# A change to a kernel

A Trainium2 kernel in Tile. Each change is traced through the code before it is run; then its result is given, and at the end why.

## The inputs

From the reference program:

~~~python
D_MODEL = 1024
BATCH = 1
SEQ = 1024
DEPTH = 1
CHUNK = 128
GM_GROUPS = 8
GM_WIDTH = 512
GM_GROUP_DIM = GM_WIDTH // GM_GROUPS
N_HEADS = 8
N_KV_HEADS = 2
HEAD_DIM = 64
Q_PER_KV = N_HEADS // N_KV_HEADS
Q_WIDTH = N_HEADS * HEAD_DIM
KV_WIDTH = N_KV_HEADS * HEAD_DIM
WINDOW = 128
BLOCK = 128
N_BRANCH = 2
D_FF = ((-(-8 * D_MODEL // 3) + 255) // 256) * 256
IN_WIDTH = 2 * GM_WIDTH + Q_WIDTH + 2 * KV_WIDTH + N_BRANCH * D_MODEL
N_MOD = 6
EPS = 1e-6
NEG_INF = -1e30
kernel_name = "hybrid_gmlp_swa_alibi_adaln_encoder"
_drawn_inputs = setup_inputs
def setup_inputs(seed: int = 0) -> dict:
    key = jax.random.key(seed)
    ks = jax.random.split(key, 20)
    f32 = jnp.float32
    def nrm(k, shape, scale):
        return jax.random.normal(k, shape, f32) * scale
    def gain(k, shape):
        return 1.0 + 0.02 * jax.random.normal(k, shape, f32)
    L, D = DEPTH, D_MODEL
    return {
        "x": nrm(ks[0], (BATCH, SEQ, D), 1.0),
        "c": nrm(ks[1], (BATCH, D), 1.0),
        "w_ada": nrm(ks[2], (L, D, N_MOD * D), 0.5 * D ** -0.5),
        "b_ada": nrm(ks[3], (L, N_MOD * D), 0.02),
        "norm1_g": gain(ks[4], (L, D)),
        "w_in": nrm(ks[5], (L, D, IN_WIDTH), D ** -0.5),
        "gm_v_g": gain(ks[6], (L, GM_WIDTH)),
        "gm_w_s": nrm(ks[7], (L, GM_GROUPS, CHUNK, CHUNK), CHUNK ** -0.5),
        "gm_b_s": gain(ks[8], (L, GM_GROUPS, CHUNK)),
        "q_norm_g": gain(ks[9], (L, HEAD_DIM)),
        "k_norm_g": gain(ks[10], (L, HEAD_DIM)),
        "attn_sink": nrm(ks[11], (L, N_HEADS), 0.5),
        "w_a": nrm(ks[12], (L, GM_WIDTH, D), GM_WIDTH ** -0.5),
        "w_b": nrm(ks[13], (L, Q_WIDTH, D), Q_WIDTH ** -0.5),
        "w_o": nrm(ks[14], (L, D, D), D ** -0.5),
        "norm2_g": gain(ks[15], (L, D)),
        "w_ffn_in": nrm(ks[16], (L, D, 2 * D_FF), D ** -0.5),
        "w_ffn_out": nrm(ks[17], (L, D_FF, D), D_FF ** -0.5),
    }
def setup_inputs(seed=0):
    import zlib
    import numpy as np
    out = dict(_drawn_inputs(seed))
    spreads = {}
    factors = {'b_ada': 2.792,
     'norm1_g': 8.0,
     'gm_v_g': 8.0,
     'gm_b_s': 8.0,
     'q_norm_g': 8.0,
     'k_norm_g': 8.0,
     'attn_sink': 8.0,
     'norm2_g': 8.0}
    for name, (base, spread) in spreads.items():
        noise = np.random.default_rng([zlib.crc32(name.encode()), seed]).standard_normal(out[name].shape)
        drawn = base * np.exp(spread * noise) if base else spread * noise
        out[name] = __import__('jax').numpy.asarray(drawn.astype(out[name].dtype))
    for name, factor in factors.items():
        out[name] = (out[name] * factor).astype(out[name].dtype)
    return out
~~~

## The kernel

This version passes the check below. Parts that the changes do not touch are left out, as marked.

~~~python
from contextlib import ExitStack
import concourse.bass as bass
import concourse.tile as tile
from concourse import mybir
from concourse.masks import make_identity
from concourse._compat import with_exitstack
F32 = mybir.dt.float32
F32R = mybir.dt.float32r
BF16 = mybir.dt.bfloat16
AF = mybir.ActivationFunctionType
ALU = mybir.AluOpType
AX = mybir.AxisListType
PSUM = bass.MemoryType.PSUM
P = 128
D = 1024
S = 1024
KT = D // P
HALF = 512
NT = HALF // P
NB = S // P
GW = 512
GROUPS = 8
HD = 64
NH = 8
NKV = 2
QPK = NH // NKV
DFF = 2816
NF = DFF // P
EPS = 1e-6
NEG = -1e30
UNIT = 1024
FA, FB, FC = 2, 1, 4
# ... lines 33 to 56 left out
):
# ... lines 58 to 60 left out
        def __init__(self, eng):
            self.eng = eng
        def __getattr__(self, name):
            f = getattr(self.eng, name)
            def call(*args, **kw):
                ins = f(*args, **kw)
                if in_order[0]:
                    tc.keep_in_program_order(ins)
                return ins
            return call
    V, A, G, T = (Engine(e) for e in (nc.vector, nc.scalar, nc.gpsimd, nc.tensor))
    pool = lambda name, bufs=1, **kw: tc.tile_pool(name=name, bufs=bufs, **kw)
    const = ctx.enter_context(pool("const"))
    wpool = ctx.enter_context(pool("wpool", 3))
    hpool = ctx.enter_context(pool("hpool", 4))
    mid = ctx.enter_context(pool("mid", 8))
    t2 = ctx.enter_context(pool("t2", 4))
    small = ctx.enter_context(pool("small", 4))
    dram = ctx.enter_context(tc.tile_pool(name="dram", bufs=1, space=bass.MemoryType.DRAM))
# ... lines 80 to 83 left out
    def nm(s):
        n_names[0] += 1
        return f"{s}_{n_names[0]}"
    def mm_bank():
        return psum.tile([P, 512], F32, tag="mm", name=nm("mm"))
    def at_bank():
        return psum.tile([P, 512], F32, tag="at", name=nm("at"))
    def tmp(dt=F32):
        return t2.tile([P, 512], dt, tag="t2", name=nm("t2"))
    def stream(tag):
        return t2.tile([P, 512], F32, tag=tag, name=nm(tag), bufs=2)
    def midt(dt, shape):
        return mid.tile([P, 2048], dt, tag="mid", name=nm("mid")).rearrange(
            "p (a b) -> p a b", a=shape
        )
    def hid():
        return hpool.tile([P, 2048], F32R, tag="h", name=nm("h")).rearrange(
            "p (a b) -> p a b", a=4
        )
    jpools = []
    def jt(dt, shape):
        return jpools[0].tile([P, 2048], dt, tag="j", name=nm("j")).rearrange(
            "p (a b) -> p a b", a=shape
        )
    def sm(n, name):
        return small.tile([P, n], F32, tag=name, name=nm(name))
    def load(dst, src):
        tc.keep_in_program_order(nc.sync.dma_start(dst, src))
    def store(dst, src):
        nc.gpsimd.dma_start(dst, src)
    def after(ins, prev):
        if prev is not None:
            tc.add_manual_dep(
                ins.ins, prev.ins.name,
                mybir.DependencyInfo(mybir.DependencyClass.NoSync, mybir.DependencyReason.DATA),
                reason="issue order")
        return ins
    def raw_unit(src):
        r = wpool.tile([P, UNIT], F32, tag="raw", name=nm("raw"))
        load(r, src)
        return r
    def unit(src, eng=None, raw=None):
        r = raw if raw is not None else raw_unit(src)
        h = wpool.tile([P, UNIT], F32R, tag="wh", name=nm("wh"))
        l = wpool.tile([P, UNIT], F32R, tag="wl", name=nm("wl"))
        A.copy(h, r)
        (eng or V).tensor_tensor(l, r, h.bitcast(F32), op=ALU.subtract)
        return h, l
    def mm3(out, a, b, first, last):
        T.matmul(out, a[0], b[0], start=first, stop=False)
        T.matmul(out, a[0], b[1], start=False, stop=False)
        T.matmul(out, a[1], b[0], start=False, stop=last)
    ident = const.tile([P, P], F32, tag="ident", name="ident")
    make_identity(nc, ident)
    identr = const.tile([P, P], F32R, tag="identr", name="identr")
    V.tensor_copy(identr, ident)
    ones = const.tile([P, P], F32, tag="ones", name="ones")
    V.memset(ones, 1.0)
    zeros = const.tile([P, P], F32R, tag="zeros", name="zeros")
    V.tensor_scalar(zeros, ones, 0.0, None, op0=ALU.mult)
    nhalf = const.tile([P, 16], F32, tag="nhalf", name="nhalf")
    V.memset(nhalf, -0.5)
    epsc = const.tile([P, 1], F32, tag="epsc", name="epsc")
    V.memset(epsc, EPS)
    cc = const.tile([P, 72], F32, tag="cc", name="cc")
    bada, g1c, g2c, bsT = cc[:, :48], cc[:, 48:56], cc[:, 56:64], cc[:, 64:72]
    badap = const.tile([P, 48], F32, tag="badap", name="badap")
    def load_cond():
        crow = wpool.tile([P, UNIT], F32, tag="raw", name="crow")[0:1, :]
        load(crow, c.unsqueeze(0))
        load(cc, cols)
        return crow
    def silu_rows(crow):
        pcs = [at_bank() for _ in range(2)]
        for i, pc in enumerate(pcs):
            T.matmul(pc, ones[0:1, :], crow[:, i * 512 : (i + 1) * 512], start=True, stop=True)
        return pcs
    def silu_cond(pcs):
        for i, pc in enumerate(pcs):
            A.activation(silu_c[:, i * 512 : (i + 1) * 512], pc, AF.Silu)
    mod = const.tile([P, 48], F32, tag="mod", name="mod")
    acc_mod = const.tile([P, 48], F32, tag="acc_mod", name="acc_mod")
    SH1, SC1, GT1, SH2, SC2, GT2 = (8 * i for i in range(6))
    def ada_dot(r, col):
        V.scalar_tensor_tensor(
            out=r, in0=r, scalar=1.0, in1=silu_c, op0=ALU.mult, op1=ALU.mult,
            accum_out=acc_mod[:, col : col + 1],
        )
    def ada_end(col, gain=None):
        o = mod[:, col : col + 1]
        if gain is None:
            V.tensor_scalar(o, acc_mod[:, col : col + 1], bada[:, col : col + 1],
                            0.5 if GT1 <= col < SH2 else 1.0, op0=ALU.add, op1=ALU.mult)
        else:
            V.scalar_tensor_tensor(
                out=o, in0=acc_mod[:, col : col + 1], scalar=badap[:, col : col + 1],
                in1=gain, op0=ALU.add, op1=ALU.mult,
            )
    def ada_pair(k):
        r = midt(F32, 2)
        load(r.rearrange("p a b -> p (a b)"), w_ada1[k])
        return r
    x1d = dram.tile([D, S], F32, tag="x1d", name="x1d")
    NP = NF // 2
    wS = dram.tile([NP, P, 4 * HALF], F32, tag="wS", name="wS")
    tA = dram.tile([NP, P, 4 * HALF], F32, tag="tA", name="tA")
    tB = dram.tile([NP, P, 4 * HALF], F32, tag="tB", name="tB")
    rows_d = lambda n, name, w=HALF: dram.tile([n, P, w], F32, tag=name, name=name)
    x0d, x1sd, pd = rows_d(KT, "x0d"), rows_d(KT, "x1sd"), rows_d(KT, "pd", 2048)
    silu_d = dram.tile([P, D], F32, tag="silu_d", name="silu_d")
# ... lines 194 to 197 left out
    silu_c = cpool.tile([P, D], F32, tag="c", name="silu_c")
    rows = apool.tile([P, GW + 2 * HD + NH], F32, tag="rows", name="rows")
    vgain, gq, gk = rows[:, :GW], rows[:, GW : GW + HD], rows[:, GW + HD : GW + 2 * HD]
    sinkb = rows[:, GW + 2 * HD :]
    gqk = apool.tile([P, HD], F32, tag="gqk", name="gqk")
    nsink = apool.tile([P, NH], F32, tag="nsink", name="nsink")
    bias = apool.tile([P, NH, 384], BF16, tag="bias", name="bias")
    def attention_constants():
        load(rows, rowv.partition_broadcast(P))
        tc.keep_in_program_order(V.scalar_tensor_tensor(
            out=gqk, in0=gq, scalar=HD ** -0.5, in1=gk, op0=ALU.mult, op1=ALU.mult))
        V.tensor_scalar(nsink, sinkb, -1.0, None, op0=ALU.mult)
    def bias_base():
        d0, d1 = tmp()[:, :384], tmp()[:, :384]
        G.iota(d0, pattern=[[1, 384]], base=-P, channel_multiplier=-1,
               allow_small_or_imprecise_dtypes=True)
        V.tensor_scalar(d1, d0, -1.0, None, op0=ALU.mult)
        V.tensor_tensor(d0, d0, d1, op=ALU.max)
        V.tensor_scalar(d1, d0, float(P), NEG, op0=ALU.is_gt, op1=ALU.mult)
        return d0, d1
    def build_bias(d0, d1, heads):
        for h in heads:
            V.scalar_tensor_tensor(
                out=bias[:, h, :], in0=d0, scalar=-(2.0 ** -(h + 1)), in1=d1, op0=ALU.mult,
                op1=ALU.add,
            )
    kbuf = apool.tile([P, 2, NKV, 5 * P], F32R, tag="kbuf", name="kbuf")
    def open_bank(bank, one, zero):
        T.matmul(bank, zero, one.unsqueeze(1).to_broadcast([P, 4, P]), start=True, stop=False)
    def rstd(sums, n, r):
        ms = sm(5, "ms")
        V.tensor_scalar(ms[:, :n], sums, 1.0 / D, EPS, op0=ALU.mult, op1=ALU.add)
        G.tensor_tensor(r[:, :n], ms[:, :n], nhalf[:, :n], op=ALU.pow)
    def col_rstd(ss, n, r):
        pt = at_bank()
        for i in range(n):
            T.matmul(pt[:, i : i + 1], ss[:, i * P : (i + 1) * P], ones[:, 0:1], start=True, stop=True)
        rstd(pt[:, :n], n, r)
    def spread(r, n):
        bc = at_bank()
        for i in range(n):
            T.matmul(bc[:, i * P : (i + 1) * P], r[:, i : i + 1].to_broadcast([P, P]), ident,
                     start=True, stop=True)
        return bc[:, : n * P]
    def ss_tile():
        return small.tile([P, 640], F32, tag="ss", name=nm("ss"), bufs=1)
    rcol = [const.tile([P, 5], F32, tag=f"rcol{i}", name=f"rcol{i}") for i in range(4)]
    def sumsq(src, first, ss):
        if first:
            A.activation(ss, src, AF.Square)
        else:
            q = tmp()
            A.activation(q, src, AF.Square)
            V.tensor_tensor(ss, ss, q, op=ALU.add)
    def modulate(src, rb, k, sc, sh, hH, hL, dst):
        shift = mod[:, sh + k : sh + k + 1]
        V.scalar_tensor_tensor(out=dst, in0=src, scalar=mod[:, sc + k : sc + k + 1], in1=rb,
                               op0=ALU.mult, op1=ALU.mult)
        A.activation(hH, dst, AF.Identity, bias=shift)
        V.scalar_tensor_tensor(out=hL, in0=dst, scalar=shift, in1=hH.bitcast(F32),
                               op0=ALU.add, op1=ALU.subtract)
    def split(src, dh, dl, eng=None):
        A.copy(dh, src)
        (eng or V).tensor_tensor(dl, src, dh.bitcast(F32), op=ALU.subtract)
# ... lines 262 to 277 left out
    def v_tile(ps):
        vt = attp.tile([P, 2, P], F32R, tag="vt", name=nm("vt"), bufs=5)
        for h in range(NKV):
            split(ps[:, h * HD : (h + 1) * HD], vt[:, h, h * HD : (h + 1) * HD],
                  vt[:, h, (1 - h) * HD : (2 - h) * HD])
        return vt
    def k_scale(ps, r, kd):
        for h in range(NKV):
            V.scalar_tensor_tensor(
                out=kd[:, h, 0, :], in0=ps[:, h * HD : (h + 1) * HD], scalar=r[:, h : h + 1],
                in1=gqk, op0=ALU.mult, op1=ALU.mult,
            )
        V.tensor_copy(kd[:, :, 1, :], kd[:, :, 0, :])
    def k_transpose(i, kds):
        n = len(kds)
        pt = at_bank()
        for h in range(NKV):
            for a, kd in enumerate(kds):
                o = (h * n + a) * P
                T.transpose(pt[:, o : o + P], kd[:, h].rearrange("p a b -> p (a b)"), ident)
        src = pt[:, : NKV * n * P].rearrange("p (h t) -> p h t", h=NKV)
        cols = slice(i * P, (i + n) * P)
        A.copy(kbuf[:, 0, :, cols], src)
        V.tensor_tensor(kbuf[:, 1, :, cols], src, kbuf[:, 0, :, cols].bitcast(F32), op=ALU.subtract)
    def q_norm(q):
        qq = tmp()
        A.activation(qq, q, AF.Square)
        ms = sm(NH, "qms")
        V.tensor_reduce(out=ms, in_=qq.rearrange("p (h d) -> p h d", d=HD), axis=AX.X, op=ALU.add)
        V.tensor_scalar(ms, ms, 1.0 / HD, EPS, op0=ALU.mult, op1=ALU.add)
        r = sm(NH, "qrs")
        G.tensor_tensor(r, ms, nhalf[:, :NH], op=ALU.pow)
        return r
    def q_mult(q, r):
        q3 = q.rearrange("p (h d) -> p h d", d=HD)
        V.tensor_tensor(q3, q3, r.unsqueeze(2).to_broadcast([P, NH, HD]), op=ALU.mult)
    def q_split(q):
        q3 = q.rearrange("p (h d) -> p h d", d=HD)
        out = []
        for g in range(2):
            qg = q3[:, g * 4 : g * 4 + 4, :]
            qhl = attp.tile([P, 512], F32R, tag="pt", name=nm("qhl"), bufs=6)
            q4 = qhl.rearrange("p (h a d) -> p h a d", a=2, d=HD)
            split(qg, q4[:, :, 0, :], q4[:, :, 1, :])
            out.append(qhl)
        return out
    def q_transpose(qhls, qdst):
        for g, qhl in enumerate(qhls):
            pt = at_bank()
            for j in range(4):
                T.transpose(pt[:, j * P : (j + 1) * P].bitcast(F32R),
                            qhl[:, j * P : (j + 1) * P], identr)
            A.copy(qdst[:, g * 4 : g * 4 + 4, :], pt.rearrange("p (h t) -> p h t", t=P))
    def window(b, koff):
        lo = max(b - 1, 0)
        hi = min(b + 1, NB - 1)
        return lo - koff, hi - lo + 1, (lo - b + 1) * P
    act = [None]
    def scores(b, koff, kv, qs):
# ... lines 337 to 341 left out
        for j in range(QPK):
# ... lines 343 to 346 left out
            lb = attp.tile([P, 384], F32, tag="lb", name=nm("lb"), bufs=8)[:, :n]
# ... lines 348 to 353 left out
    def exps(lbs, nmx, es, kv):
        V.tensor_tensor(es, sinkb[:, kv * QPK : (kv + 1) * QPK], nmx, op=ALU.add)
        den = sm(QPK, "den")
        for j in range(QPK):
            act[0] = after(A.activation(lbs[j], lbs[j], AF.Exp, bias=nmx[:, j : j + 1], scale=-1.0,
                                        accum_out=den[:, j : j + 1]), act[0])
        act[0] = after(A.activation(es, es, AF.Exp), act[0])
        return den
    def normalise(lbs, es, den):
        V.tensor_tensor(den, den, es, op=ALU.add)
        V.reciprocal(den, den)
        for j in range(QPK):
            V.tensor_scalar(lbs[j], lbs[j], den[:, j : j + 1], None, op0=ALU.mult)
    def transposed(lbs):
        pts = []
        for c in range(0, lbs[0].shape[-1], P):
            pt = at_bank()
            for j in range(QPK):
                T.transpose(pt[:, j * P : (j + 1) * P], lbs[j][:, c : c + P], ident)
            pH = attp.tile([P, 512], F32R, tag="pt", name=nm("pH"), bufs=6)
            pL = attp.tile([P, 512], F32R, tag="pt", name=nm("pL"), bufs=6)
            split(pt, pH, pL)
            pts.append((pH, pL))
        return pts
# ... lines 378 to 392 left out
    EARLY = 6
    Q = HALF
    firsts, raw2 = {}, []
    def first_unit(i):
        r = raw_unit(w_gate[EARLY - 2 + i])
        h, l = (firsts[p][:, i * UNIT : (i + 1) * UNIT] for p in range(2))
        A.copy(h, r)
        V.tensor_tensor(l, r, h.bitcast(F32), op=ALU.subtract)
        return h, l
# ... lines 402 to 407 left out
    sums = []
    ada_queue = (
        [(GT1 + i, None) for i in range(8)]
        + [(SC2 + i, g2c[:, i : i + 1]) for i in range(8)]
# ... lines 412 to 415 left out
    def ada_load():
        if ada_queue:
            col, gain = ada_queue.pop(0)
            ada_ahead.append((col, gain, raw_unit(w_ada2[col - GT1])))
    def ada_next(more=True):
        if not ada_ahead:
            return
        col, gain, r = ada_ahead.pop(0)
        ada_dot(r, col)
        ada_end(col, gain)
        if more:
            ada_load()
    ada_halves = []
    def ada_half_load(tag="hs"):
        if ada_queue:
            col, gain = ada_queue.pop(0)
            t = [stream(tag) for _ in range(2)]
            for i in range(2):
                load(t[i], w_ada2[col - GT1][:, i * 512 : (i + 1) * 512])
            ada_halves.append((col, gain, t))
    def ada_pair_load():
        i = ada_queue[0][0] - GT1
        t = midt(F32, 2)
        store(t, w_ada2[i : i + 2].rearrange("a p b -> p a b"))
        for j in range(2):
            col, gain = ada_queue.pop(0)
            ada_ahead.append((col, gain, t[:, j, :]))
    def ada_half(more=None):
# ... lines 444 to 455 left out
    def x_rows(hf, k):
        return xT[k * P : (k + 1) * P, hf * HALF : (hf + 1) * HALF]
    def flat(t):
        return t.rearrange("p a b -> p (a b)")
    def added(dst, src):
        V.tensor_tensor(dst, dst, src, op=ALU.add)
    next_x = {}
    def x_square(i):
        if i == 0:
            next_x["ms"] = sm(8, "xms")
        t, c = i // 2, i % 2
        xk = stream("hs")
        load(xk, xr[t * P : (t + 1) * P, c * 512 : (c + 1) * 512])
        A.activation(xk, xk, AF.Square, accum_out=next_x["ms"][:, i : i + 1])
    def x_rstd():
        m = next_x["ms"].rearrange("p (t c) -> p t c", c=2)
        s = sm(4, "xs4")
        V.tensor_tensor(s, m[:, :, 0], m[:, :, 1], op=ALU.add)
        rstd(s, NT, rcol[1])
    nsh = const.tile([P, 16], F32, tag="nsh", name="nsh")[:, :8]
    blk = {}
    chunk = {}
    def block_load(k, name):
        if k < 4:
            if name == "b1":
                chunk[name] = stream("xs")
                G.tensor_tensor(chunk[name], *(x[:, k, :].bitcast(F32) for x in blk["B22"]), op=ALU.add)
                return
            chunk[name] = stream("hs" if name[0] == "a" else "xs")
            store(chunk[name], (x0d if name[0] == "a" else x1sd)[4 * int(name[1]) + k])
    def block_part(name, k, src, kind, bias=None):
        if k == 0:
            blk[name] = (kind(), kind())
        h, l = (x[:, k, :] for x in blk[name])
        if bias is None:
            A.copy(h, src)
            return lambda: V.tensor_tensor(l, src, h.bitcast(F32), op=ALU.subtract)
        A.activation(h, src, AF.Identity, bias=bias)
        return lambda: V.scalar_tensor_tensor(out=l, in0=src, scalar=bias, in1=h.bitcast(F32),
                                              op0=ALU.add, op1=ALU.subtract)
# ... lines 496 to 528 left out
        V.tensor_tensor(a1, b1, a1, op=ALU.subtract)
# ... lines 530 to 535 left out
    raws, gunits, acc, held = {}, {}, {}, []
    def gate_load(d):
        raws[d] = raw_unit(w_ga[d]), raw_unit(w_gb[d])
    def gate_prep_a(d):
        gunits[d] = [unit(None, V, raws[d][0])]
    def gate_sums(d):
        r, b = raws[d]
        s1 = tmp()
        V.tensor_tensor(s1, b[:, :Q], b[:, Q:], op=ALU.add)
        added(b[:, :Q], r[:, :Q])
        raws[d] = r, b, s1
    def begin_split(src, n=UNIT):
        h, l = (wpool.tile([P, UNIT], F32R, tag=x, name=nm(x)) for x in ("wh", "wl"))
        A.copy(h, src)
        return (h, l), lambda: V.tensor_tensor(l, src, h.bitcast(F32), op=ALU.subtract)
    def gate_prep_b(d):
        w, low = begin_split(raws[d][1])
        h, l, s1 = tmp(F32R), tmp(F32R), raws[d][2]
        A.copy(h, s1)
        gunits[d] += [w, None, (h, l)]
        def rest():
            r = raws[d][0]
            added(r[:, :Q], s1)
            added(r[:, Q:], r[:, :Q])
            V.tensor_tensor(l, s1, h.bitcast(F32), op=ALU.subtract)
        return low, rest
    def gate_prep_c(d):
        gunits[d][2], low = begin_split(raws.pop(d)[0])
        return low
    GSTEP = ((0, 0, "B11", 0), (1, 0, "T3", 1), (0, 1, "B21", 0), (2, 0, "T2", 2),
             (1, 1, "T4", 1), (3, 0, "T1", 2), (2, 1, "B22", 2))
    def gate_step(d, i):
        u, part, name, b = GSTEP[i]
        first = i in (0, 1, 3)
        if first:
            acc[d, b] = at_bank() if b == 2 else mm_bank()
        w, t, bank = gunits[d][u], blk[name], acc[d, b]
        for k in range(4):
            ks = slice(part * Q + k * P, part * Q + (k + 1) * P)
            for j, (p, q) in enumerate(((0, 0), (0, 1), (1, 0))):
                T.matmul(bank, w[p][:, ks], t[q][:, k, :], start=first and k + j == 0,
                         stop=k == 3 and j == 2, skip_group_check=True)
# ... lines 578 to 592 left out
    def branch_load(d):
        branch_t[d] = midt(F32, 4)
        store(flat(branch_t[d]), pd[d])
    def gating(d, hf=None, out=None):
        g, b = gate_t[d], branch_t[d]
        cs = slice(0, 4) if hf is None else slice(2 * hf, 2 * hf + 2)
        V.scalar_tensor_tensor(out=g[:, cs, :], in0=g[:, cs, :], scalar=1.0, in1=b[:, cs, :],
                               op0=ALU.add, op1=ALU.mult)
        for h in range(2) if hf is None else (hf,):
            o = g[:, 2 * h, :] if out is None or h else out
            V.tensor_tensor(o, g[:, 2 * h, :], g[:, 2 * h + 1, :], op=ALU.add)
            if out is None or h:
                store(md[h][d], o)
    def half(hf):
        base = hf * NT
        koff = 0 if hf == 0 else NT - 1
        if hf == 0:
# ... lines 610 to 645 left out
            wk = [wpool.tile([P, UNIT], F32R, tag=x, name=nm(x)) for x in ("wh", "wl")]
# ... lines 647 to 651 left out
            A.copy(rb[:, HALF:], spread(rcol[0][:, NT : NT + 1], 1))
            hH = [hid(), hid()]
            hL = [hid(), hid()]
        else:
            hH, hL = h_next
# ... lines 657 to 738 left out
        for b in range(3):
            w = 512 if hf == 0 and b < 2 else 256
            r = attp.tile([P, 512], F32, tag="pt", name=nm("kraw"), bufs=6)
# ... lines 742 to 744 left out
        def v_product(k):
            wv = wvs[k // 2]
            o = (k % 2) * 512
            for t in range(NT):
                cols = slice(t * P, (t + 1) * P)
                mm3(vps[t], (hH[k // 4][:, k % 4, cols], hL[k // 4][:, k % 4, cols]),
                     (wv[0][:, o : o + 512], wv[1][:, o : o + 512]), k == 0, k == KT - 1)
# ... lines 752 to 757 left out
        def prepare(eng=G):
            if srcs:
                units.append(unit(srcs.pop(0), eng))
        def begin_unit():
            r = raw_unit(srcs.pop(0))
            h, l = (wpool.tile([P, UNIT], F32R, tag=x, name=nm(x)) for x in ("wh", "wl"))
            A.copy(h, r)
            units.append((h, l))
            return lambda: V.tensor_tensor(l, r, h.bitcast(F32), op=ALU.subtract)
        def prepare_due():
            for _ in range(due[0]):
                prepare()
            due[0] = 0
        def gate_part(wg, pg, ks):
            for k in ks:
                kc = slice(k * P, (k + 1) * P)
                mm3(pg, (wg[0][:, kc], wg[1][:, kc]),
                    (hH[k // 4][:, k % 4, :], hL[k // 4][:, k % 4, :]), k == 0, k == KT - 1)
        def gate(wg):
            pg = mm_bank()
            gate_part(wg, pg, range(KT))
            return pg
# ... lines 780 to 793 left out
        def gate_filler(i, ks):
            if ks[0] == 0:
                gates0.append(mm_bank())
            gate_part(units[4 + i], gates0[i], ks)
            if ks[-1] == KT - 1 and i < 2:
                due[0] += 1
        fillers = [(u_filler, k, (t, t + 1)) for k in range(KT) for t in (0, 2)]
        fillers += [(gate_filler, i, (k, k + 1)) for i in range(4) for k in range(0, KT, 2)]
        def fill(n):
            for _ in range(n):
                if fillers:
                    f = fillers.pop(0)
                    f[0](*f[1:])
        if hf == 0:
            def x_spread():
                bc = spread(rcol[1], NT)
                next_x["rb"] = ss_tile()[:, :HALF]
                A.copy(next_x["rb"], bc)
            xks = {}
            def x_load(k):
                xks[k] = stream(("hs", "xs")[k % 2])
                load(xks[k], xT[k * P : (k + 1) * P, HALF:])
            def x_mod(k):
                if k == 0:
                    t = [hid() for _ in range(4)]
                    h_next.extend((t[::2], t[1::2]))
                if k + 2 < KT:
# ... lines 821 to 830 left out
            def x_low(k):
                hi, lo = (t[k // 4][:, k % 4, :] for t in h_next)
                V.scalar_tensor_tensor(out=lo, in0=xks.pop(k),
                                       scalar=mod[:, SH1 + k : SH1 + k + 1],
                                       in1=hi.bitcast(F32), op0=ALU.add, op1=ALU.subtract)
# ... lines 836 to 847 left out
        kdt = mid.tile([P, 2048], F32, tag="mid", name=nm("kd")).rearrange(
# ... lines 849 to 868 left out
        def q_step(s):
            i, kv = work[s]
            return scores(base + i, koff, kv, qs[i // 2][:, (i % 2) * 8 : (i % 2) * 8 + 8, :])
# ... lines 872 to 966 left out
        def gate_act(pg):
            sg = tmp()
            A.activation(sg, pg, AF.Tanh, scale=0.5)
            return sg
# ... lines 971 to 989 left out
        else:
            apool_ctx.close()
            jpools.append(ffn_ctx.enter_context(pool("j", 6, reuse_waits="tile")))
            kinds = (lambda: midt(F32R, 4)), (lambda: jt(F32R, 4)), hid
            blk["B22"] = (hH[1], hL[1])
            for x in ("b0", "a0", "b1", "a1"):
# ... lines 996 to 1050 left out
    def held_projection():
        w, t = held.pop()
        pb = at_bank()
        for k in range(4):
            kc = slice(k * P, (k + 1) * P)
            mm3(pb, (w[0][:, kc], w[1][:, kc]), (t[0][:, k, :], t[1][:, k, :]), k == 0, k == 3)
        c = tmp()
        A.copy(c, pb)
        nc.scalar.dma_start(pd[KT - 1][:, 2 * Q : 3 * Q], c)
    m0 = []
    def m_tiles(kind):
        return [(kind(F32R, 4), kind(F32R, 4)) for _ in range(2)]
    m_src = {}
    def m_load(m, hf, k, t=None):
        m_src[k] = t = stream("hs") if t is None else t
        store(t, md[hf][k])
    def m_split(m, k):
        h, l = (x[:, k % 4, :] for x in m[k // 4])
        split(m_src.pop(k), h, l)
# ... lines 1070 to 1146 left out
        if not last:
            low_b()
            if d in (3, 4, 5):
                ada_half("hs")
            low_s()
    in_order[0] = False
    for k in (4, 5, 7):
        m_split(m0, k)
    gate_step(KT - 1, 6)
    gate_evict(KT - 1, 6)
    gating(KT - 1, 1)
    m = m0
    for hf in range(2):
        if hf == 1:
            h2[0] = [[hid(), hid()], [hid(), hid()]]
            x1B.extend([midt(F32, 4), midt(F32, 4)])
            h2m.extend([midt(F32, 4), midt(F32, 4)])
            for part in range(2):
                firsts[part] = flat(jt(F32R, 4))
        ss = ss_tile()[:, :HALF]
        def mod2(d):
            xk = stream("hs")
            load(xk, x1d[d * P : (d + 1) * P, :HALF])
            hi, lo = (t[d // 4][:, d % 4, :] for t in h2[0])
            modulate(xk, rb, d, SC2, SH2, hi, lo, h2m[d // 4][:, d % 4, :])
        for d in range(KT):
            wo = wo_next
            if d < KT - 1:
                wo_next = unit(w_o[d + 1])
            elif hf == 0:
                wo_next = unit(w_o[0])
            else:
                raw1 = raw_unit(w_gate[1])
                raw2.append(raw_unit(w_gate[2]))
            if hf == 1 and d == 6:
                early.append(unit(w_gate[0], V))
            in_order[0] = hf == 1 and d > 5
            if hf == 1 and d in (2, 4):
                early.append(first_unit(d // 2 - 1))
            xk = stream("xs")
            load(xk, x_rows(hf, d))
            pw = mm_bank()
            for k in range(KT):
                if hf == 1 and (d, k) == (1, 0):
                    col_rstd(sums[0], NT, rcol[2])
                if hf == 1 and (d, k) == (2, 0):
                    rb = spread(rcol[2], NT)
                kc = slice(k * P, (k + 1) * P)
                mm3(pw, (wo[0][:, kc], wo[1][:, kc]),
                    (m[k // 4][0][:, k % 4, :], m[k // 4][1][:, k % 4, :]), k == 0, k == KT - 1)
            if hf == 1:
                for i in {2: (0,), 3: (1,), 4: (2, 3), 5: (4,), 6: (5, 6), 7: (7,)}.get(d, ()):
                    mod2(i)
            x1 = tmp() if hf == 0 else x1B[d // 4][:, d % 4, :]
            V.scalar_tensor_tensor(out=x1, in0=pw, scalar=mod[:, GT1 + d : GT1 + d + 1], in1=xk,
                                   op0=ALU.mult, op1=ALU.add)
            sumsq(x1, d == 0, ss)
            store(x1d[d * P : (d + 1) * P, hf * HALF : (hf + 1) * HALF], x1)
            if hf == 0:
                if d == 0:
                    m1 = m_tiles(jt)
                else:
                    m_split(m1, d - 1)
                m_load(m1, 1, d)
                if d == KT - 1:
                    m_split(m1, d)
                if d in (0, 2, 4):
                    ada_pair_load()
                if 0 < d < 7:
                    ada_next(False)
            if hf == 1 and d == KT - 1:
                early.append(unit(None, V, raw1))
        in_order[0] = False
        sums.append(ss)
        if hf == 0:
            m = m1
    assert len(ada_queue) == 8
    def fpt(name):
        return jt(F32R, 4)
    B11, B21 = ((h2[0][0][q], h2[0][1][q]) for q in range(2))
    T1, T2 = ((fpt(f"{n}h"), fpt(f"{n}l")) for n in ("tt1", "tt2"))
    def split_low(src, h, l):
        V.tensor_tensor(l, src, h.bitcast(F32), op=ALU.subtract)
    def split2(src, h, l):
        A.copy(h, src)
        split_low(src, h, l)
    def pool_dma(dst, src):
        nc.gpsimd.dma_start(dst, src)
    def dma(dst, src):
        nc.sync.dma_start(dst, src)
    def wtiles(n=UNIT):
        h = wpool.tile([P, UNIT], F32R, tag="wh", name=nm("wh"))
        l = wpool.tile([P, UNIT], F32R, tag="wl", name=nm("wl"))
        return h[:, :n], l[:, :n]
    RG, RU, U = {}, {}, {}
    def gate_raw(f):
        r = wpool.tile([P, UNIT], F32, tag="raw", name=nm("raw"))
        dma(r, w_gate[f])
        return r
    def load_gate(f):
        if f < NF:
            RG[f] = gate_raw(f)
        else:
            fetch(f - NF)
    def load_up(f):
        if f < NF:
            RU[f] = ups[f % 2]
            dma(RU[f], w_up[f])
    def prep(f, u, part):
        g, r = RG[f], RU.get(f)
        if part == 0:
            if u == 1:
                V.tensor_tensor(ws[:, Q:], r[:, :Q], r[:, Q:], op=ALU.add)
                V.scalar_tensor_tensor(out=ws[:, :Q], in0=ws[:, Q:], scalar=-1.0, in1=g[:, :Q],
                                       op0=ALU.mult, op1=ALU.subtract)
            elif u == 2:
                V.tensor_tensor(ws[:, Q:], g[:, :Q], r[:, :Q], op=ALU.add)
                V.tensor_tensor(ws[:, :Q], g[:, Q:], ws[:, :Q], op=ALU.subtract)
            U[f, u] = wtiles(UNIT if u < 3 else Q)
            A.copy(U[f, u][0], (g, ws, ws, r[:, Q:])[u])
            return
        h, l = U[f, u]
        V.tensor_tensor(l, (g, ws, ws, r[:, Q:])[u], h.bitcast(F32), op=ALU.subtract)
        if u == 2:
            load_gate(f + 3)
        if u == 3:
            load_up(f + 2)
    STEPS = ((0, 0, "B11", "a", True), (0, 1, "B21", "b", True), (1, 0, "T2", "a", False),
             (1, 1, "T1", "c", True), (2, 1, "T3", "a", False), (2, 0, "B22", "c", False),
             (3, 0, "T4", "a", False))
    BLK = {"B11": B11, "B21": B21, "T1": T1, "T2": T2}
    banks, keep, hidden = {}, {}, {}
    def product(f, i):
        u, part, t, b, first = STEPS[i]
        t = BLK[t]
        if first:
            banks[f, b] = mm_bank() if b == "a" and f % 6 > 1 else at_bank()
        o = banks[f, b]
        w = U[f, u]
        for k in range(4):
            ks = slice(part * Q + k * P, part * Q + (k + 1) * P)
            h, l = w[0][:, ks], w[1][:, ks]
            x, y = t[0][:, k, :], t[1][:, k, :]
            for j, (p, q) in enumerate(((h, x), (h, y), (l, x))):
                T.matmul(o, p, q, start=first and k + j == 0, stop=k == 3 and j == 2,
                         skip_group_check=True)
    def plain_row(f):
        o = banks[f, "x"] = at_bank()
        w = U[f, 3]
        for part, t in enumerate((B11, B21)):
            for k in range(4):
                ks = slice(part * Q + k * P, part * Q + (k + 1) * P)
                for j, (p, q) in enumerate(((0, 0), (0, 1), (1, 0))):
                    T.matmul(o, w[p][:, ks], t[q][:, k, :], start=part + k + j == 0,
                             stop=part == 1 and k == 3 and j == 2)
    def hidden_tiles(f):
        e, t = divmod(f, 2)
        if e not in hidden:
            hidden[e] = [mid.tile([P, 2048], F32, tag="mid", name=nm("hid"))]
        o = hidden[e][0]
        return [o[:, i * Q : (i + 1) * Q] for i in (2 * t, 2 * t + 1)]
    def evict_plain(f):
        V.tensor_tensor(hidden_tiles(f)[0], banks[f, "x"], keep[f, "s"], op=ALU.mult)
    def evict(f, i):
        a, b, c = (banks.get((f, x)) for x in "abc")
        e, t = divmod(f, 2)
        if i == 0:
            keep[f, "s"] = stream("hs") if f in (4, 5) else tmp()
            A.copy(keep[f, "s"], a)
        elif i == 1:
            s = keep[f, "s"]
            V.tensor_tensor(s, b, s, op=ALU.add)
            A.activation(s, s, AF.Silu)
        elif i == 2:
            keep[f, "v"] = tmp() if f == 1 else stream("xs")
            A.copy(keep[f, "v"], a)
        elif i == 3:
            keep[f, "c"] = stream("xs")
            A.copy(keep[f, "c"], c)
        elif i == 4:
            V.tensor_tensor(keep[f, "c"], a, keep[f, "c"], op=ALU.add)
        elif i == 5:
            v = keep[f, "v"]
            V.tensor_tensor(v, c, v, op=ALU.add)
            A.activation(v, v, AF.Silu)
        else:
            o = hidden_tiles(f)
            if (f, 3) not in PLAIN:
                V.scalar_tensor_tensor(out=o[0], in0=a, scalar=-1.0, in1=keep[f, "s"],
                                       op0=ALU.mult, op1=ALU.mult)
            V.scalar_tensor_tensor(out=o[1], in0=keep[f, "c"], scalar=-1.0, in1=keep[f, "v"],
                                   op0=ALU.mult, op1=ALU.mult)
    later = []
    def run_later(n):
        for _ in range(n):
            if later:
                later.pop(0)()
    def hidden_sums(f):
        e, t = divmod(f, 2)
        if t == 0:
            hidden[e].append(mid.tile([P, 2048], F32, tag="mid", name=nm("hid")))
        o, n = hidden[e]
        b = [o[:, i * Q : (i + 1) * Q] for i in range(4)]
        d = [n[:, i * Q : (i + 1) * Q] for i in range(4)]
        if t == 0:
            later.append(lambda: V.tensor_tensor(d[0], b[0], b[1], op=ALU.subtract))
            return
        pool_dma(tA[e], o)
        later.append(lambda: V.scalar_tensor_tensor(out=d[1], in0=d[0], scalar=-1.0, in1=b[3],
                                                    op0=ALU.mult, op1=ALU.subtract))
        later.append(lambda: V.tensor_tensor(d[2], b[3], b[1], op=ALU.subtract))
        later.append(lambda: (V.scalar_tensor_tensor(out=d[3], in0=d[1], scalar=-1.0, in1=b[2],
                                                     op0=ALU.mult, op1=ALU.subtract),
                              pool_dma(tB[e], n)))
    wo_raw = {}
    def load_out(e):
        wo_raw[e] = mid.tile([P, 2048], F32, tag="mid", name=nm("wo"))
        for t in range(2):
            pool_dma(wo_raw[e][:, t * UNIT : (t + 1) * UNIT], w_out[2 * e + t])
    def out_sums(e, part):
        w = wo_raw[e]
        a11, a21, a12, a22 = (w[:, i * Q : (i + 1) * Q] for i in range(4))
        out, a, b = ((a22, a21, a22), (a21, a11, a21), (a11, a22, a11), (a12, a11, a12))[part]
        V.tensor_tensor(out, a, b, op=ALU.add)
        if part == 3:
            pool_dma(wS[e], w)
    X0, X1 = x1B
    SHA = lambda k: mod[:, SH2 + k : SH2 + k + 1]
    chain = []
    def scaled(x, k, col, rb):
        V.scalar_tensor_tensor(out=x[:, k, :], in0=x[:, k, :], scalar=mod[:, SC2 + col : SC2 + col + 1],
                               in1=rb, op0=ALU.mult, op1=ALU.mult)
    def low(src, t, k):
        V.tensor_tensor(t[1][:, k, :], src, t[0][:, k, :].bitcast(F32), op=ALU.subtract)
    def t1_sum(k):
        V.tensor_tensor(X0[:, k, :], h2m[0][:, k, :], X0[:, k, :], op=ALU.subtract)
        A.copy(T1[0][:, k, :], X0[:, k, :])
    def t2_sum(k):
        V.scalar_tensor_tensor(out=X0[:, k, :], in0=X1[:, k, :], scalar=SHA(k + 4),
                               in1=X0[:, k, :], op0=ALU.add, op1=ALU.add)
        A.copy(T2[0][:, k, :], X0[:, k, :])
    def t34_sum(q, k):
        m = h2m[q][:, k, :]
        V.scalar_tensor_tensor(out=m, in0=X0[:, k, :], scalar=SHA(k + 4 * q), in1=m,
                               op0=ALU.subtract, op1=ALU.subtract)
        A.copy(BLK[("T3", "T4")[q]][0][:, k, :], m)
    def b22_low(k):
        t = BLK["B22"]
        V.scalar_tensor_tensor(out=t[1][:, k, :], in0=X1[:, k, :], scalar=SHA(k + 4),
                               in1=t[0][:, k, :].bitcast(F32), op0=ALU.add, op1=ALU.subtract)
    def b22_high(k):
        A.activation(BLK["B22"][0][:, k, :], X1[:, k, :], AF.Identity, bias=SHA(k + 4))
    def chain_12(rb):
        for k in range(4):
            chain.append(lambda k=k: scaled(X0, k, k, rb))
            chain.append(lambda k=k: t1_sum(k))
            chain.append(lambda k=k: scaled(X1, k, k + 4, rb))
            if k:
                chain.append(lambda k=k: low(X0[:, k - 1, :], T2, k - 1))
            chain.append(lambda k=k: low(X0[:, k, :], T1, k))
            chain.append(lambda k=k: t2_sum(k))
        chain.append(lambda: low(X0[:, 3, :], T2, 3))
    def chain_rest():
        def new_block(name):
            if name == "B22":
                BLK[name] = (fpt("b22h"), fpt("b22l"))
                for k in range(4):
                    b22_high(k)
            else:
                BLK[name] = (midt(F32R, 4), midt(F32R, 4))
        for name, q in (("T3", 0), ("B22", None), ("T4", 1)):
            for k in range(4):
                if q is None:
                    chain.append(lambda k=k: (k or new_block("B22"), b22_low(k)))
                    continue
                chain.append(lambda k=k, q=q, name=name: (k or new_block(name), t34_sum(q, k)))
                if k:
                    chain.append(lambda k=k, q=q, name=name:
                                 low(h2m[q][:, k - 1, :], BLK[name], k - 1))
            if q is not None:
                chain.append(lambda q=q, name=name: low(h2m[q][:, 3, :], BLK[name], 3))
    def run_chain(n):
        for _ in range(n):
            if chain:
                chain.pop(0)()
    PLAIN = ((0, 3),)
    order = [(f, u) for f in range(NF) for u in range(1 if f < EARLY else 0, 4) if (f, u) not in PLAIN]
    steps = [(f, i) for f in range(NF) for i in range(2 if f < EARLY else 0, 7 if f else 6)]
    place = {fu: n for n, fu in enumerate(order)}
    parts = [(fu, p) for fu in order for p in range(2)]
    done = [0]
    def prepare(to, n=99):
        while n and done[0] < min(len(parts), 2 * to + 2):
            (f, u), p = parts[done[0]]
            prep(f, u, p)
            done[0] += 1
            n -= 1
    def out_row(e, t, d):
        return w_out[2 * e + t][:, d * Q : (d + 1) * Q]
    def blk(x, i):
        return lambda e: x[e][:, i * Q : (i + 1) * Q]
    OUT = (
        (lambda e: out_row(e, 0, 0), blk(tA, 0), 1, True),
        (lambda e: out_row(e, 1, 0), blk(tA, 2), 1, False),
        (blk(wS, 1), blk(tB, 2), 0, True),
        (lambda e: out_row(e, 1, 1), blk(tB, 3), 0, False),
        (blk(wS, 3), blk(tB, 0), 1, True),
        (blk(wS, 0), blk(tB, 1), 1, False),
        (blk(wS, 2), blk(tA, 3), 1, False),
    )
    work = [(i, e) for i in range(7) for e in range(NP)]
    raws, ready = {}, {}
    outp = []
    def fetch(n):
        if n < len(work):
            i, e = work[n]
            if outp:
                r = outp[0].tile([P, UNIT], F32, tag="raw2", name=nm("raw2"))
            else:
                r = wpool.tile([P, UNIT], F32, tag="raw", name=nm("raw"))
            raws[n] = r
            dma(r[:, :Q], OUT[i][0](e))
            dma(r[:, Q:], OUT[i][1](e))
    def split_step(n):
        if n < len(work):
            if n % 5 < 3:
                ready[n] = wtiles()
            else:
                ready[n] = [outp[0].tile([P, UNIT], F32R, tag=f"o{x}", name=nm(f"o{x}"), bufs=2)
                            for x in "hl"]
            split2(raws[n], *ready[n])
    again = []
    def gain_dots(f, i):
        if f == EARLY and i == 0:
            again.extend(stream("hs") for _ in range(2))
            for j in range(2):
                dma(again[j], silu_d[:, j * 512 : (j + 1) * 512])
        n = (7 * (f - EARLY) + i) % 10 if f >= EARLY and ada_queue else 0
        if n == 2:
            again[2:] = [tmp(), tmp()]
            for j in range(2):
                dma(again[2 + j], w_ada2[ada_queue[0][0] - GT1][:, j * 512 : (j + 1) * 512])
        if n in (6, 7):
            j = n - 6
            col = ada_queue[0][0]
            part = sm(16, "part")[:, :1]
            V.scalar_tensor_tensor(out=again[2 + j], in0=again[2 + j], scalar=1.0, in1=again[j],
                                   op0=ALU.mult, op1=ALU.mult,
                                   accum_out=part if j else acc_mod[:, col : col + 1])
            if j:
                added(acc_mod[:, col : col + 1], part)
                ada_end(col)
                ada_queue.pop(0)
    with tc.manual_schedule():
        U[4, 0], U[5, 0], U[0, 0], U[1, 0] = early
        buf = mid.tile([P, 2048], F32, tag="mid", name=nm("ws"))
        ws, ups = buf[:, :UNIT], (buf[:, UNIT:], cpool.tile([P, UNIT], F32, tag="c", name="ru"))
        g3 = gate_raw(3)
        load_gate(0)
        load_up(0)
        load_up(1)
        product(0, 0)
        U[2, 0] = wtiles()
        split2(raw2[0], *U[2, 0])
        evict(0, 0)
        load_gate(1)
        product(0, 1)
        col_rstd(sums[1], NT, rcol[3])
        evict(0, 1)
        U[3, 0] = wtiles()
        split2(g3, *U[3, 0])
        load_gate(2)
        product(1, 0)
        rb = spread(rcol[3], NT)
        evict(1, 0)
        prepare(0, 1)
        chain_12(rb)
        for f in range(1, EARLY):
            for i in range(2):
                if (f, i) == (1, 0):
                    continue
                product(f, i)
                if (f, i) == (3, 1):
                    U[0, 3] = wtiles()
                    A.copy(U[0, 3][0], RU[0])
                run_chain(3)
                evict(f, i)
                if i and f == 2:
                    prepare(0)
                if i and f > 3:
                    prepare(1, 1)
                if (f, i) == (3, 1):
                    split_low(RU[0], *U[0, 3])
        run_chain(99)
        prepare(1)
        load_up(2)
        plain_row(0)
        chain_rest()
        run_chain(4)
        evict_plain(0)
        for f, i in steps:
            product(f, i)
            if chain:
                run_chain(2 if (f, i) < (0, 5) else 0)
            u = place[f, STEPS[i][0]]
            copies = f and i in (0, 2, 3) or f < 2 and i in (4, 5)
            if copies:
                evict(f, i)
            prepare(u + 2, 1)
            if chain:
                run_chain(2 if (f, i) != (0, 5) else 0)
            if i == 6 or f < EARLY:
                prepare(u + 2, 1)
            if not copies:
                evict(f, i)
            if (f, i) == (0, 5):
                evict(0, 6)
            gain_dots(f, i)
            if i == 6 or (f, i) == (0, 5):
                hidden_sums(f)
            elif f > 2:
                run_later(1)
            if f >= EARLY:
                e, p = divmod(7 * (f - EARLY) + i, 10)
                if e < NP and p == 0:
                    load_out(e)
                if e < NP and p == 5:
                    later.extend(lambda e=e, p=p: out_sums(e, p) for p in range(4))
            if f == NF - 1 and i > 4:
                split_step(i - 5)
        ffn_ctx.close()
        outp.append(ctx.enter_context(pool("outp", 9)))
        run_later(99)
        for n in range(3, 12):
            fetch(n)
        for n in range(2, 4):
            split_step(n)
        acc = [[None, None], [None, None]]
        c1, e7, e4 = (midt(F32, 4) for _ in range(3))
        def load_acc(q, hf):
            acc[q][hf] = midt(F32, 4)
            pool_dma(acc[q][hf], x1d[q * HALF : (q + 1) * HALF, hf * HALF : (hf + 1) * HALF]
                .rearrange("(a p) t -> p a t", p=P))
        def put(q, hf, d):
            (dma if (q, hf) == (0, 1) else pool_dma)(
                outT[(4 * q + d) * P : (4 * q + d + 1) * P, hf * HALF : (hf + 1) * HALF],
                acc[q][hf][:, d, :])
        def finish(i, d, bank):
            gt = mod[:, GT2 + d : GT2 + d + 1]
            if i == 0:
                A.copy(c1[:, d, :], bank)
            elif i == 1:
                o = acc[0][0][:, d, :]
                V.scalar_tensor_tensor(out=o, in0=bank, scalar=gt, in1=o, op0=ALU.mult, op1=ALU.add)
                put(0, 0, d)
            elif i == 2:
                V.tensor_tensor(e7[:, d, :], bank, c1[:, d, :], op=ALU.add)
            elif i == 3:
                V.tensor_tensor(e4[:, d, :], bank, c1[:, d, :], op=ALU.add)
            elif i == 4:
                V.tensor_tensor(e4[:, d, :], e4[:, d, :], bank, op=ALU.subtract)
            elif i == 5:
                last5[d] = tmp()
                A.copy(last5[d], bank)
            else:
                o = acc[0][1][:, d, :]
                V.scalar_tensor_tensor(out=o, in0=bank, scalar=gt, in1=o, op0=ALU.mult, op1=ALU.add)
                put(0, 1, d)
        last5 = {}
        def finish_rest(i, d):
            if i == 3:
                o = acc[0][1][:, d, :]
                V.scalar_tensor_tensor(out=o, in0=c1[:, d, :], scalar=mod[:, GT2 + d : GT2 + d + 1],
                                       in1=o, op0=ALU.mult, op1=ALU.add)
            elif i == 5:
                for x in (e4, e7):
                    V.tensor_tensor(x[:, d, :], last5[d], x[:, d, :], op=ALU.add)
        def second_row(d):
            for hf, x in enumerate((e4, e7)):
                o = acc[1][hf][:, d, :]
                V.scalar_tensor_tensor(out=o, in0=x[:, d, :], scalar=ngt[:, d : d + 1], in1=o,
                                       op0=ALU.mult, op1=ALU.add)
                put(1, hf, d)
        ngt = sm(4, "ngt")
        V.tensor_scalar(ngt, mod[:, GT2 + 4 : GT2 + 8], -1.0, None, op0=ALU.mult)
        def step_mm(n, d):
            i, e = work[n]
            _, _, b, first = OUT[i]
            w = ready[n]
            ds, ts = slice(d * P, (d + 1) * P), slice(Q, 2 * Q)
            for j, (p, q) in enumerate(((0, 0), (0, 1), (1, 0))):
                T.matmul(sets[b][d], w[p][:, ds], w[q][:, ts], start=first and e + j == 0,
                         stop=e == NP - 1 and j == 2, skip_group_check=True)
        sets = {}
        for n, (i, e) in enumerate(work):
            _, _, b, first = OUT[i]
            if e == 0 and first:
                sets[b] = [at_bank() if b else mm_bank() for _ in range(4)]
            last = n == len(work) - 1
            if n < len(work) - 2:
                for d in range(4):
                    step_mm(n, d)
            elif last:
                for d in range(4):
                    for m in (n - 1, n):
                        step_mm(m, d)
            split_step(n + 4)
            fetch(n + 12)
            if n in (8, 24, 40, 52):
                m = (8, 24, 40, 52).index(n)
                load_acc(m // 2, m % 2)
            if e == NP - 1:
                for d in range(4):
                    finish(i, d, sets[b][d])
            if e < 4:
                finish_rest(i - 1, e)
            if i == 6 and 4 <= e < 8:
                second_row(e - 4)
def _layout(inputs):
    import numpy as np
    def ft(w):
        k, n = w.shape
        return w.reshape(k // 128, 128, n // 128, 128).transpose(2, 1, 0, 3).reshape(n // 128, 128, k)
    def tm(w, kk):
        k, n = w.shape
        return w.reshape(k // 128 // kk, kk, 128, n).transpose(0, 2, 1, 3).reshape(-1, 128, kk * n)
    def col(v):
        return v.reshape(-1, 128).T
    a = {k: np.asarray(v) for k, v in inputs.items()}
    x = a["x"][0]
    xt = x.T
    w_in = a["w_in"][0]
    w_b = a["w_b"][0].reshape(2, 4, 64, 1024).transpose(1, 0, 2, 3).reshape(512, 1024)
    w_f = a["w_ffn_in"][0]
    ada = a["w_ada"][0].T.reshape(6, 8, 128, 1024)
    out = {
        "xT": xt,
        "xr": x[512:],
        "c": a["c"][0],
        "cols": np.concatenate([col(a["b_ada"][0]), col(a["norm1_g"][0]), col(a["norm2_g"][0]),
                                a["gm_b_s"][0].T], axis=1),
        "rowv": np.concatenate([a["gm_v_g"][0], a["q_norm_g"][0], a["k_norm_g"][0],
                                a["attn_sink"][0]]),
        "w_ada1": ada[[1, 0]].transpose(1, 2, 0, 3).reshape(8, 128, 2048),
# ... lines 1691 to 1705 left out
def kernel(**inputs):
# ... lines 1707 to 1713 left out
    for name, a in _layout(inputs).items():
        arrays[f"in_{name}_dram"] = a
        args.append(nc.dram_tensor(f"in_{name}_dram", a.shape, _mybir.dt.from_np(a.dtype), kind="ExternalInput").ap())
    args.append(nc.dram_tensor("out_0_dram", (1024, 1024), _mybir.dt.float32, kind="ExternalOutput").ap())
# ... lines 1718 to 1723 left out
~~~

## The check

Each version is built for the chip and then run in the instruction-level simulator with its race detector on. The run must end, and the outputs must be finite and agree with the reference within bounds. A version can fail by a data race, a semaphore race, a deadlock, NaN or inf, wrong values, a read of memory that it has not written, or a refusal by the build. The simulator fills memory that was never written with NaN and refuses most reads of bytes that still belong to an earlier tile. Tile gives a tile its slot at its first write; tiles of one tag take their slots in the order in which the code first writes them, while other ready work may be reordered; a deadlock over slots is found when the kernel is built.

## Change 1, to the kernel above

~~~diff
--- before.py
+++ after.py
@@ -1344,14 +1344,13 @@
     def hidden_sums(f):
         e, t = divmod(f, 2)
         if t == 0:
-            hidden[e].append(mid.tile([P, 2048], F32, tag="mid", name=nm("hid")))
+            return
+        hidden[e].append(mid.tile([P, 2048], F32, tag="mid", name=nm("hid")))
         o, n = hidden[e]
         b = [o[:, i * Q : (i + 1) * Q] for i in range(4)]
         d = [n[:, i * Q : (i + 1) * Q] for i in range(4)]
-        if t == 0:
-            later.append(lambda: V.tensor_tensor(d[0], b[0], b[1], op=ALU.subtract))
-            return
         pool_dma(tA[e], o)
+        later.append(lambda: V.tensor_tensor(d[0], b[0], b[1], op=ALU.subtract))
         later.append(lambda: V.scalar_tensor_tensor(out=d[1], in0=d[0], scalar=-1.0, in1=b[3],
                                                     op0=ALU.mult, op1=ALU.subtract))
         later.append(lambda: V.tensor_tensor(d[2], b[3], b[1], op=ALU.subtract))
~~~

### Trace

1. Hunks. The one hunk alters `hidden_sums`. For even f it now returns at once. For odd f it makes the second tile `n` (tag `mid`, 8 slots, [128, 2048] fp32), issues `pool_dma(tA[e], o)`, then queues the `d[0]` subtract ahead of `d[1]`, `d[2]`, `d[3]`. Shapes, DRAM tiles and operands stay the same; what moves is when `n` is first written and how many items are in `later`.

2. Does `hidden[e]` hold two entries when unpacked? `hidden_tiles(f)` makes entry 0 on the even f, and the append now runs on odd f before `o, n = hidden[e]`. Two entries, closed. Is the data order kept? `d[0] = b[0] - b[1]` precedes `d[1]`, which reads it, in a first-in-first-out list on the vector engine. `b[0]`, `b[1]` come from the even f and are not overwritten. The values are the same, and `tB[e]` is still sent after `d[3]`.

3. How many `mid` slots are free for this traffic? In the main loop `ws` (`buf`) lives until the last `prep`, and T3 and T4 hold two `midt` tiles each until the last products. That is 5 of 8. `X0`, `X1`, `h2m[0]`, `h2m[1]` end with the chain; B22 is in `jt`. Three slots A, B, C remain for `o`, `n` and `wo_raw`.

4. First trips. `run_later(1)` runs only for f > 2 and i < 6. o0 takes A, o1 B (written at f=2, i=6). After f=1 the queue holds e0's four items, run at (3,2)..(3,5), so n0 takes C at (3,2). e1's four run at (4,2)..(4,5), n1 in A, freed by e0's `d[3]`. o2 takes C at (4,6), after the `tB[0]` send. Nothing runs in f=5. e2's four run at (6,0)..(6,3): n2 in B, then `load_out(0)` takes A. No stall.

5. Middle trips. At (6,6) o3 takes C, freed at (6,3). `out_sums(0)`, queued at (6,5), runs at (7,0)..(7,3); `load_out(1)` at count 10, (7,3), takes B. e3's four, queued at (7,6), run at (8,0)..(8,3) with n3 in A. Count 15 at (8,1) queues `out_sums(1)` behind them: parts 0 and 1 at (8,4), (8,5). At (8,6) o4 takes C and `load_out(2)`, count 20, takes A. Parts 2 and 3 run at (9,0), (9,1), freeing B.

6. Next trip. Count 25 is (9,4): `out_sums(2)` is queued after that step's `run_later`, so part 0 runs at (9,5). `hidden_sums(9)` at (9,6) adds four e4 items. The queue is p1, p2, p3, d0, d1, d2, d3: seven items. f=10 gives six calls, i=0..5: p1, p2, p3, d0, d1, d2. `load_out(3)`, count 30, comes at (10,2) and takes B; n4, first written at (10,3), takes A after the `wS[2]` send.

7. What does `evict(10, 6)` find? `hidden_tiles(10)` makes o5 and the vector engine writes it first. A is n4, whose `d[3]` and `tB[4]` send are still to come. B is wo3, whose `out_sums(3)` has not been queued. C is o4, which e4's `d[3]` must still read:
`V.scalar_tensor_tensor(out=d[3], in0=d[1], scalar=-1.0, in1=b[2],`
That item runs only at (11,0), after `evict(10, 6)` in the code. The i=6 step calls `hidden_sums`, not `run_later`. So o5's first write waits for a release that lies behind it on the same vector engine.

8. Does the same count clear the version before the change? There e4's `d[0]` was queued at (8,6) and ran at (9,1), so the list at (9,6) was p1, p2, p3, d1, d2, d3: six items for six calls. `d[3]` ran at (10,5) and o4 was free for o5 at (10,6). The model fits that version with nothing to spare, and the change adds exactly one item.

9. Could the order be rearranged to escape? The loop is inside `with tc.manual_schedule():`, which by its name and its use here keeps the written order; and n4 precedes o5 among first writes of the tag. Under that kept order a later `d[3]` cannot pass the waiting evict.

10. Weighing. Values and DRAM traffic stay right, and no unordered access was found. The fault is a circular wait for `mid` slots at (10,6), certain from the counts and found at the build before any value exists. Deadlock is the forecast; the remaining doubt is a slot count altered by a line not printed.

Verdict before the run: it deadlocks (chance of passing: 4 in 100).

### Result

The version deadlocked.

~~~text
DeadlockException: Deadlock detected!
Tile raw_1360_7425 (needed by I-7426, InstDMACopy from kernel.py::1236) is waiting for a slot of tag 'raw' of pool 'wpool' (bufs=3); all of that tag's slots are held by raw_1302_7007, raw_1321_7147, raw_1341_7286.
Tile hid_1354_7386 (needed by I-7387, InstTensorScalarPtr from kernel.py::66) is waiting for a slot of tag 'mid' of pool 'mid' (bufs=8); all of that tag's slots are held by hid_1314_7106, hid_1335_7249, mid_1186_6119, mid_1187_6120, mid_1196_6192, mid_1197_6193, wo_1345_7310, ws_1148_5830.
If the tiles on a line above must be live at the same time, raise bufs= for their tag or give some of them another tag.
  line 1717, in kernel: with _tile.TileContext(nc) as tc:
~~~

## Trying a fix

Step 7 found it: hid_1354 is o5, and hid_1314, hid_1335 and wo_1345 are o4, n4 and wo3; the other five are `ws`, T3 and T4. The raw line follows from that block. One repair is to bring the odd row back to three queued items.

~~~diff
--- before.py
+++ after.py
@@ -1351,7 +1351,7 @@
         d = [n[:, i * Q : (i + 1) * Q] for i in range(4)]
         pool_dma(tA[e], o)
-        later.append(lambda: V.tensor_tensor(d[0], b[0], b[1], op=ALU.subtract))
-        later.append(lambda: V.scalar_tensor_tensor(out=d[1], in0=d[0], scalar=-1.0, in1=b[3],
-                                                    op0=ALU.mult, op1=ALU.subtract))
+        later.append(lambda: (V.tensor_tensor(d[0], b[0], b[1], op=ALU.subtract),
+                              V.scalar_tensor_tensor(out=d[1], in0=d[0], scalar=-1.0, in1=b[3],
+                                                     op0=ALU.mult, op1=ALU.subtract)))
         later.append(lambda: V.tensor_tensor(d[2], b[3], b[1], op=ALU.subtract))
         later.append(lambda: (V.scalar_tensor_tensor(out=d[3], in0=d[1], scalar=-1.0, in1=b[2],
~~~

At (9,6) the queue is p1, p2, p3 and three e4 items, so `d[3]` runs at (10,5) and frees o4 before o5 at (10,6). The new risk is the changed order of n and wo. Recounted through f=21, the o, n and wo tiles never exceed three, with full use among other places at (8,6), (14,6) and (18,6). The vector order keeps `d[0]` ahead of `d[1]`, so values stay right. A pass is likely. Chance of passing: 93 in 100.

The patched version passed the check.

The run confirms that three queued items per odd row let the build finish and the outputs agree; the patched version was not run on a chip. The patch cures the fault and keeps the later first write of `n`. It gives up draining `d[0]` and `d[1]` in separate steps: one call of `run_later` now issues both. Row 10 still has six items for six calls, so no margin was gained. Three items per odd row is one repair and not the only possible one: one more call of `run_later` in row 10 before `evict(10, 6)` and one in row 20 before `evict(20, 6)`, where the count is the same, would also bring `d[3]` ahead of o5 and o10 there, but that version was not run.

## Why change 1 failed

The deciding rule is that a tile's slot comes free only after its last use, so where that use and the first write that needs the slot are on the same engine, under a kept program order that use has to stand before the first write. That a slot is taken at the first write comes from the check's description; that the order is kept, from `tc.manual_schedule()` as the code uses it. Before the change, `d[0]` left the list at (9,1), ahead of row 10, and the six items that remained just fitted the six calls.

On a chip. The build stops while the instructions are being ordered, so no program exists and nothing reaches a chip.

The trace in hindsight. Steps 6 and 7 decided it and hold: seven items against six calls, with no free slot left for o5. Step 8's six items for six calls holds too, and the patched version passed with that same count. Step 9 rested partly on the name of `manual_schedule`; the results fit the kept order. The trace did not foresee the `raw` line. Its doubt about a slot count altered by an unprinted line was settled by the list of holders.

To carry over. When a change moves queued work later in a list drained at a fixed rate, count items against calls up to the next tile of the same tag, and check that the item freeing its slot runs before that tile's first write.
